# A change to a kernel

A Trainium2 kernel in raw Bass. Each change is traced through the code before it is run; then its result is given, and at the end why.

## The inputs

From the reference program:

~~~python
D_MODEL = 1024
BATCH = 1
SEQ = 256
DEPTH = 1
HEAD_DIM = 64
N_Q_HEADS = 8
N_KV_HEADS = 2
Q_PER_KV = N_Q_HEADS // N_KV_HEADS
ATTN_WIDTH = N_Q_HEADS * HEAD_DIM
KV_WIDTH = N_KV_HEADS * HEAD_DIM
WINDOW = 128
ATTN_BLOCK = WINDOW
ROPE_THETA = 10000.0
CONV_WIDTH = D_MODEL - ATTN_WIDTH
CONV_K = 3
IN_PROJ_WIDTH = ATTN_WIDTH + 2 * KV_WIDTH + 3 * CONV_WIDTH
SPLITS = (ATTN_WIDTH, ATTN_WIDTH + KV_WIDTH, ATTN_WIDTH + 2 * KV_WIDTH,
          ATTN_WIDTH + 2 * KV_WIDTH + CONV_WIDTH, ATTN_WIDTH + 2 * KV_WIDTH + 2 * CONV_WIDTH)
PEER_HEADS = 8
PEER_KEYS = 128
PEER_EXPERTS = PEER_KEYS * PEER_KEYS
PEER_TOPK = 16
PEER_QDIM = 256
PEER_HALF = PEER_QDIM // 2
PEER_CHUNK = 128
N_MOD = 6
EPS = 1e-6
NEG = -1e30
N_META = 16
S5_WIDTH = D_MODEL // 2
S5_GROUP = 16
S5_GROUPS = S5_WIDTH // S5_GROUP
S5_STATE = 64
DT_MIN = 1e-3
DT_MAX = 1e-1
M_HEADS = 4
M_DK = D_MODEL // 8
M_DV = D_MODEL // 4
M_QK_WIDTH = M_HEADS * M_DK
M_V_WIDTH = M_HEADS * M_DV
M_CHUNK = 64
def setup_inputs(seed=0):
    out = dict(first_inputs(seed))
    for name, value in second_inputs(seed + 1).items():
        if name != "x":
            out[name + "_2"] = value
    return out
def setup_inputs(seed=0):
    import zlib
    import numpy as np
    out = dict(_drawn_inputs(seed))
    spreads = {}
    factors = {'norm1_g': 6.857,
     'q_norm_g': 8.0,
     'k_norm_g': 8.0,
     'sinks': 64.0,
     'attn_out_g': 8.0,
     'conv_out_g': 8.0,
     'norm2_g': 8.0,
     'peer_wq': 3.906,
     'peer_subkeys': 3.933,
     'peer_u': 4.337,
     'peer_v': 3.873,
     'qk_conv_b_2': 8.0,
     's5_lambda_re_2': 64.0,
     's5_lambda_im_2': 58.248,
     's5_log_dt_2': 60.952,
     's5_b_re_2': 64.0,
     's5_b_im_2': 64.0,
     's5_c_re_2': 64.0,
     's5_c_im_2': 64.0,
     'm_norm_g_2': 7.803,
     'ln1_b_2': 2.681,
     'b_up_2': 4.607,
     'ln2_b_2': 2.759}
    for name, (base, spread) in spreads.items():
        noise = np.random.default_rng([zlib.crc32(name.encode()), seed]).standard_normal(out[name].shape)
        drawn = base * np.exp(spread * noise) if base else spread * noise
        out[name] = __import__('jax').numpy.asarray(drawn.astype(out[name].dtype))
    for name, factor in factors.items():
        out[name] = (out[name] * factor).astype(out[name].dtype)
    return out
~~~

## The kernel

This version passes the check below. Parts that the changes do not touch are left out, as marked.

~~~python
from contextlib import ExitStack
import math
import numpy as np
import concourse.bass as bass
from concourse import mybir
ALU = mybir.AluOpType
ACT = mybir.ActivationFunctionType
F32 = mybir.dt.float32
U32 = mybir.dt.uint32
I32 = mybir.dt.int32
X = mybir.AxisListType.X
P = 128
D = 1024
KD = D // P
SEQ = 256
TT = SEQ // P
META = 16
# ... lines 18 to 30 left out
HP = 2 * HEADS
S5G, S5H, S5P = 32, 16, 64
SI = S5G * S5P // P
MH, DK, DV = 4, 128, 256
# ... lines 35 to 45 left out
STEPS = 8
WINOGRAD = 7
PRODUCT_BANK = {1: 0, 2: 1, 3: 2, 5: 3, 7: 4, 6: 5, 4: 6}
LAST_BANK = 7
UP_PLACE = {1: (0, 0), 6: (0, 1), 2: (1, 0), 5: (1, 1), 3: (2, 0), 7: (2, 1), 4: (3, 0)}
UP_BANKS = 4
# ... lines 52 to 72 stand in the diff
PACK_AT, PACK_W = {}, 0
for _name, _w in PACK:
    PACK_AT[_name] = (PACK_W, PACK_W + _w)
    PACK_W += _w
U0, Q0, K0, V0, O0, IF0, GS0, GM0 = 0, 512, 1024, 1536, 2560, 3584, 3592, 4616
def plan():
    chunks, groups, lasts = [], [], []
    def add(name, w, c, n, k0=0, kt=KD, gs=(), last=None):
        chunks.append((name, w, k0, kt, c, n))
        groups.append(list(gs))
        lasts.append(last or (gs[-1] if gs else None))
    def ada(lo, hi, summed=True):
        for i in range(lo, hi):
# ... lines 86 to 101 left out
    ada(6, 8, summed=False)
# ... lines 103 to 112 left out
    by_tile = [(nm + str(t), m) for t in range(TT) for nm in ("u", "q2", "k2") for m in range(4)]
    for nm, c in (("u", U0), ("q2", Q0), ("k2", K0)):
# ... lines 115 to 141 left out
for _i, _nm in enumerate(("u1", "q21", "k21")):
    LAST_USE[LAST_ADA + 1 + _i] = (_nm, 3)
NARROW = {("wq", _i): (0, 1) for _i in range(8, HP)}
NARROW.update({("wqb", _i): (0, 1) for _i in range(8)})
NARROW.update({("ada", _i): (0, 1) for _i in (10, 11)})
NARROW.update({("wqa", _i): (2, 3) for _i in range(4)})
NARROW.update({("ada", 2): (0, 0), ("ada", 0): (1, 1), ("ada", 3): (6, 6), ("ada", 1): (7, 7)})
# ... lines 149 to 155 stand in the diff
    for _g in _gs:
        if _g in NARROW:
            _bank = NARROW[_g][_g[1] % 2]
        else:
            _bank = _next % ACC
# ... lines 161 to 183 stand in the diff
            return ctx.enter_context(nc.sbuf_tensor(name, shape, dt))
        def sem(name):
            return ctx.enter_context(nc.semaphore(name))
        def over(ap, axis, n):
            ap = ap.unsqueeze(axis)
            shape = list(ap.shape)
# ... lines 190 to 194 left out
        hbuf = sb("hbuf", [P, TT, D])
        modr = sb("modr", [P, 6 * D])
        wk = sb("work", [P, 8704])
        G = sb("gathered", [P, GW * D])
        vec = sb("vectors", [P, 4 * D])
        pack = sb("pack", [P, PACK_W])
        ident = sb("ident", [P, P])
# ... lines 202 to 226 left out
        psum = ctx.enter_context(nc.psum_tensor("psum", [P, 8, 512], F32))
# ... lines 228 to 233 left out
        S = G[:, 3848:4872].rearrange("p (j k) -> p j k", j=QPK)
# ... lines 235 to 242 left out
        def query_part(k, lo, hi):
            if k < 2:
                return spare_u[:, 512 * k + lo:512 * k + hi]
            if k < 4:
                return hbuf[:, 0, 512 * (k - 2) + lo:512 * (k - 2) + hi]
            if k < 6:
                return vec[:, 2816 + 512 * (k - 4) + lo:2816 + 512 * (k - 4) + hi]
            if k < 7:
                return vec[:, 2048 + lo:2048 + hi]
            if hi <= 256:
                return rope_t[:, :, :, :].rearrange("p a t n -> p (a t n)")[:, lo:hi]
            return mask[:, :, :].rearrange("p b n -> p (b n)")[:, lo - 256:hi - 256]
# ... lines 255 to 260 left out
        ada_part = vec[:, 2816:3840].rearrange("p (s n) -> p s n", s=2)
        rp = wk[:, 2304:3584].rearrange("p (n a b) -> p n a b", n=2, b=HD // 2)
        A1, A2, attn_g = vec[:, 0:D], vec[:, D:2 * D], vec[:, 2 * D:2 * D + AW]
        qg, kg = vec[:, 2560:2624], vec[:, 2624:2688]
        sinks = vec[:, 2688:2696]
        shift1, scale1, gate1, shift2, scale2, gate2 = (modr[:, D * i:D * (i + 1)] for i in range(6))
# ... lines 267 to 281 left out
        rows = G[:, :].rearrange("p (s n) -> p s n", s=NU + NV)
        u_rows = rows[:, 0:NU, :]
        def v_row(e):
            k = V_AT[e]
            if k < NV:
# ... lines 287 to 293 stand in the diff
        xmeta = wk[0:META, 4096:5120]
        bc_raw = wk[:, 5120:6144].rearrange("p (s i h) -> p s i h", s=4, i=SI)
        bb = wk[:, 6144:7168].rearrange("p (s i h) -> p s i h", s=4, i=SI)
        bd = wk[:, 7168:8192].rearrange("p (s n) -> p s n", s=2)
# ... lines 298 to 306 left out
        turn_a = modr[:, 4248:4792].rearrange("p (s i n) -> p s i n", s=2, i=SI)
        bdT = modr[:, 0:1024].rearrange("p (s q n) -> p s q n", s=2, q=4)
        cd = modr[:, 1024:2048].rearrange("p (s i n) -> p s i n", s=2, i=SI)
        qk_in = modr[:, 2048:4248].rearrange("p (m n) -> p m n", m=8)
        gyT = uT[:, :, META:LEN]
        row_a = modr[0:MH, 4792:5608].rearrange("p (s n) -> p s n", s=3)
        meta_part = modr[:, 5632:6144]
# ... lines 314 to 320 left out
        num_banks = [psum[:, b:b + 2, 0:DV + 1] for b in (6, 4)]
        QW = 4 * LEN
        s5t = [wk[:, QW * i:QW * (i + 1)].rearrange("p (i n) -> p i n", i=4) for i in range(8)]
        PT = wk[:, 0:3072].rearrange("p (b h n) -> p b h n", b=3, h=MH)
# ... lines 325 to 327 left out
        m_norm, ln1_g, ln1_b = vec[:, 0:D], vec[:, D:2 * D], vec[:, 2 * D:3 * D]
        ln2_g, ln2_b = modr[:, 0:D], modr[:, D:2 * D]
# ... lines 330 to 333 left out
        up_first, up_common = (G[:, 11264 + 256 * _i:11520 + 256 * _i].rearrange("p (m n) -> p m n", m=2)
# ... lines 335 to 346 left out
        v_full = [sem(f"v_full{i}") for i in range(NV + 4 * RING)]
        S_ = {}
        def flag(name):
            if name not in S_:
                S_[name] = sem(name)
            return S_[name]
        def group_wait(eng, name, i):
            g = (name, i)
            eng.wait_ge(bank_full[GROUP_BANK[g]], GROUP_USE[g] + 1)
# ... lines 356 to 400 left out
        def read_wait(eng, name, i):
            g = (name, i)
            eng.wait_ge(bank_free[GROUP_BANK[g]], GROUP_USE[g] + 1)
        def summed_wait(eng, t):
            eng.wait_ge(flag("expert_summed"), EXPERTS * (t + 1))
        def tile_range(t):
            return (0 if t == 0 else META + P), META + (t + 1) * P
# ... lines 408 to 412 left out
        def _(sp):
            for c, (_, w, k0, kt, col, n) in enumerate(CHUNKS):
                b = BEFORE[c]
                if c == FRONT:
                    turn_wait(sp, "h1", 1, 1)
                    src = T[w].rearrange("(k p) n -> p k n", p=P)[:, :, col:col + n]
                    for lo, hi, part in ((0, 4, modr[:, 0:2 * D]), (4, 6, hbuf[:, 1, :]), (6, 8, vec[:, 0:D])):
                        sp.dma_start(part.rearrange("p (k n) -> p k n", n=n), src[:, lo:hi, :]).then_inc(
                            out_full, 16)
                    continue
                if c == LATE_QUERY:
                    sp.wait_ge(flag("conv_merged"), 2)
                    sp.wait_ge(flag("attn_normed"), 2)
                    group_wait(sp, "ada", 7)
                    src = T[w].rearrange("(k p) n -> p k n", p=P)[:, :, col:col + n]
                    for part, rows_ in ((spare_u[:, 0:D], src[:, 0:2, :]), (vec[:, 2816:3840], src[:, 4:6, :])):
                        sp.dma_start(part.rearrange("p (k n) -> p k n", n=n), rows_).then_inc(query_full, 16)
                    sp.dma_start(vec[:, 2048:2560], src[:, 6, :]).then_inc(query_full, 16)
# ... lines 431 to 434 left out
                    sp.dma_start(hbuf[:, 0, :].rearrange("p (k n) -> p k n", n=n), src[:, 2:4, :]).then_inc(
                        query_full, 16)
                    continue
                if b in LAST_USE:
# ... lines 439 to 441 left out
                    else:
                        group_wait(sp, name, i)
# ... lines 444 to 447 left out
                if c == LAST_ADA + 1:
                    turn_read_wait(sp, "sc", TT - 1, 3)
                    group_wait(sp, "ada", 11)
# ... lines 451 to 455 left out
                if c in (LAST_ADA + 1, LAST_ADA + 2):
                    sp.wait_ge(flag("expert_summed"), SPILL_DONE[SLOT[c]])
                if c == LAST_ADA + 3:
                    sp.wait_ge(flag("expert_summed"), TT * EXPERTS - LATE_LOAD)
# ... lines 460 to 462 left out
                if c == LAST_ADA + 4:
                    sp.wait_ge(flag("h0_ready"), TT)
                    for i, lo in ((0, V0), (1, O0), (2, GS0), (3, GM0)):
                        sp.dma_start(vec[:, D * i:D * (i + 1)], rowvec("b_in_2", lo, lo + D)).then_inc(
# ... lines 467 to 472 left out
        def _(pool):
# ... lines 474 to 506 left out
            def gather_u(e):
                r, k, slot = e // ROUTE, e % ROUTE, e % NU
# ... lines 509 to 515 left out
                ).then_inc(u_full[slot], 16)
            def gather_v(e):
                r, k, slot = e // ROUTE, e % ROUTE, V_AT[e]
                if V_BEFORE[e] is not None:
                    pool.wait_ge(flag("expert_summed"), V_BEFORE[e] + 1)
                elif slot >= NV:
# ... lines 522 to 524 left out
                    else:
                        group_wait(pool, *last)
# ... lines 527 to 533 left out
                ).then_inc(v_full[slot], 16)
            gather_u(0)
            for e in range(TT * EXPERTS):
                if e + 1 < TT * EXPERTS:
                    gather_u(e + 1)
                gather_v(e)
            for t in range(3):
                for n in range(2):
                    read_wait(pool, "v2", 3 * n + t)
            pool.wait_ge(flag("in_bias2"), 64)
            v_bias = vec[:, 0:D].rearrange("p (h n) -> p h n", h=MH)
# ... lines 545 to 547 left out
            for i, (nm, dst) in enumerate((("o2", otok), ("gs", gs), ("gm", gm))):
                for j in range(2 * TT):
                    read_wait(pool, nm, j)
                pool.tensor_tensor(dst, dst, over(vec[:, D * (i + 1):D * (i + 2)], 1, TT),
# ... lines 552 to 560 left out
        def _(pe):
            used = [0]
            w_out = [None, None]
            def begin_turn(*u):
# ... lines 565 to 574 stand in the diff
                        last = pe.transpose(bank[:, j * rows_:(j + 1) * rows_],
                                            src[:, k * P:(k + 1) * P], ident[0:rows_, 0:rows_])
                    last.then_inc(turned, 1)
            def next_chunk():
                c = used[0]
                used[0] += 1
                if c == FRONT:
                    pe.wait_ge(out_full, 48)
                    return lambda k, lo, hi: out_parts[k][:, lo:hi]
                if c == LATE_QUERY:
                    pe.wait_ge(query_full, 96)
                    return lambda k, lo, hi: query_part(k, lo, hi)
# ... lines 587 to 589 left out
                return lambda k, lo, hi: w[:, k, lo:hi]
            def group(name, i, lhs, rhs, kt, m, n, mid=None):
# ... lines 592 to 594 left out
                for k in range(kt):
                    last = pe.matmul(psum[0:m, bank, 0:n], lhs(k), rhs(k),
# ... lines 597 to 603 left out
            def by_feature(name, i, w, m, lo, hi):
                group(name, i, lambda k: w(k, m * P, (m + 1) * P), lambda k: featT[:, k, lo:hi],
                      KD, P, hi - lo)
            def ada(i, w=None):
                bank = begin_turn("ada", i, 0)
                row = i < 4
                if row:
                    pe.matmul(bank[0:32, :], ones[0:1, 0:32], modr[0:1, 512 * i:512 * (i + 1)],
                              start=True, stop=False)
                w = next_chunk() if w is None else w
# ... lines 614 to 626 left out
            def tile_by_tile(name, src, ready, products, turn=None, before=None):
# ... lines 628 to 634 left out
                for t in range(TT):
                    if t == 0:
                        tile(0)
                        if before:
                            pe.wait_ge(flag(before), 1)
# ... lines 640 to 648 left out
            def first_chunk(name, ready, nm):
# ... lines 650 to 652 left out
                for t in range(TT):
                    lo, hi = t * P, (t + 1) * P
# ... lines 655 to 716 left out
            def turn_rotated(t):
# ... lines 718 to 724 left out
                pe.transpose(bank[:, 0:P], qkr[:, t, AW:QKW], ident[:, :]).then_inc(turned, 1)
# ... lines 726 to 811 left out
            def second_out(ks):
# ... lines 813 to 818 left out
                if ks[-1] == 3:
# ... lines 820 to 836 left out
            transpose_tile("h2", 0, hbuf[:, 0, :], ready=(flag("h2_ready"), 1))
            turn_read_wait(pe, "h2", 0, 1)
            wq_w = {0: next_chunk()}
            for a in range(4):
                by_feature("wqa", a, wq_w[0], a, 0, P)
            pe.wait_ge(flag("in_sk"), 16)
            for a in range(4):
                read_wait(pe, "wqa", a)
# ... lines 845 to 850 left out
            for a in range(4, 8):
                by_feature("wqa", a, wq_w[1], a % 4, 0, P)
# ... lines 853 to 855 left out
            for a in range(4, 8):
                read_wait(pe, "wqa", a)
            score_step(1, 0)
            def sum_expert(e):
# ... lines 860 to 866 stand in the diff
            in2_chunks = {}
            def tile_columns(nm, t):
                if t == 0:
                    in2_chunks[nm] = next_chunk()
                lo, hi = tile_range(t)
                for m in range(4):
                    by_feature(nm + str(t), m, in2_chunks[nm], m, lo, hi)
            for e in range(EXPERTS):
                sum_expert(e)
                if e == TURN_H2:
                    transpose_tile("h2", 1, hbuf[:, 1, :], ready=(flag("h2_ready"), 2))
                if e == min(WQB_AT):
                    turn_read_wait(pe, "h2", 1, 1)
                if e in WQB_AT:
                    a = WQB_AT[e]
                    by_feature("wqb", a, wq_w[a // 4], a % 4, P, SEQ)
                if e in WQ_AT:
                    a = WQ_AT[e]
                    by_feature("wq", a, wq_w[a // 4], a % 4, 0, SEQ)
                for b, t in SCORE_AT.get(e, ()):
                    for a in range(4 * b, 4 * b + 4):
                        read_wait(pe, "wqb" if b < 2 else "wq", a)
                    score_step(b, t)
                if e in ADA_AT:
                    ada(ADA_AT[e])
# ... lines 892 to 894 left out
                if e - 4 in ADA_AT:
                    ada_sum(ADA_AT[e - 4])
                if e in LN0_AT:
                    i = LN0_AT[e]
                    bank = begin_turn("ln0", i, 0)
                    if i == 0:
# ... lines 901 to 923 stand in the diff
                for q in range(4):
                    last = pe.transpose(bank[:, q * P:(q + 1) * P], bd[:, c, q * P:(q + 1) * P],
                                        ident[:, :])
                last.then_inc(turned, 1)
            tile_columns("k2", 0)
            transpose_tile("h0", 1, hbuf[:, 1, :], ready=(flag("h0_ready"), 2))
            turn_read_wait(pe, "h0", 1, 1)
            def s5_in(q, i):
                if i == 0:
                    read_wait(pe, "u1", q)
# ... lines 934 to 940 left out
                for j in range(2):
                    lo = 32 * (2 * (i // 2) + j)
                    pe.matmul(psum[:, 6 + j, 0:LEN], bdT[lo:lo + 32, c, q, :], uT[lo:lo + 32, q, :],
                              start=True, stop=True).then_inc(flag("bu_full"), 1)
            def s5_out(q):
# ... lines 946 to 948 left out
                for i in range(4):
                    for c in range(2):
                        last = pe.matmul(psum[32 * i:32 * i + 32, 6, 0:SEQ], cd[:, c, 4 * q + i, :],
                                         s5t[2 + c][:, i, META:LEN], start=(c == 0), stop=(c == 1))
                last.then_inc(flag("y_full"), 1)
            lo1, hi1 = tile_range(1)
            for m in range(4):
                by_feature("u1", m, in2_chunks["u"], m, lo1, hi1)
            for m in range(4):
                s5_in(0, m)
                by_feature("q21", m, in2_chunks["q2"], m, lo1, hi1)
            for m in range(4):
                by_feature("k21", m, in2_chunks["k2"], m, lo1, hi1)
# ... lines 962 to 1041 left out
            for b in range(3):
                nr = META if b == 0 else P
                lo = 0 if b == 0 else META + (b - 1) * P
                for hh in range(2):
# ... lines 1046 to 1049 left out
                    first = P if b == 2 else 0
# ... lines 1051 to 1085 left out
            def up_products(n, w):
# ... lines 1087 to 1101 left out
                if n == 2:
                    for m in range(4):
                        read_wait(pe, "up", m)
                elif n > 2:
                    pe.wait_ge(flag("up_mixed"), 2 * (n - 2))
                for i, (bank, side) in UP_PLACE.items():
# ... lines 1108 to 1112 left out
                    for m in range(2):
                        at = 256 * side + P * m
# ... lines 1115 to 1157 left out
            for i, bank in enumerate((LAST_BANK, PRODUCT_BANK[1], PRODUCT_BANK[6], PRODUCT_BANK[2])):
                t, half = i // 2, i % 2
# ... lines 1160 to 1163 left out
                for k in range(4):
                    last = pe.matmul(psum[:, bank, :], ffT[:, 28 + k, t * P:(t + 1) * P],
                                     w(k, 512 * half, 512 * (half + 1)), start=(k == 0), stop=(k == 3))
                last.then_inc(flag("down_done"), 1)
        @block.scalar
        def _(act):
# ... lines 1170 to 1172 left out
            load(modr[0:1, 0:2 * D], T["ada_b"][0:2 * D].partition_broadcast(1), "in_mod")
# ... lines 1174 to 1192 left out
            def read_ada(i):
                at = ADA_ORDER.index(i)
                if at >= 2:
                    group_wait(act, "ada", ADA_ORDER[at - 2])
                read_turn(ada_part[:, ADA_ORDER.index(i) % 2, :], turn_bank("ada", i, 0), "ada", i, 0)
            act.wait_ge(flag("in_x"), 16)
            act.wait_ge(flag("consts"), 1)
            for t in range(TT):
                row_root(xres[:, t, :], t, junk_a, D, "n1_sd")
# ... lines 1202 to 1209 stand in the diff
                group_wait(act, name, i)
                src = bank_of(name, i)[0:m, 0:n]
                ins = act.activation(dst, src, func, **kw) if func else act.copy(dst, src)
                read_out(ins, name, i)
# ... lines 1214 to 1222 left out
            def head_roots(t):
                act.wait_ge(flag("qk_ss"), t + 1)
                at = slice(10 * t, 10 * t + 10)
                root(qrs[:, at], qss[:, at], HD, eps_c, "qk_sd")
# ... lines 1227 to 1234 left out
            load(modr[:, 2 * D:], rowvec("ada_b", 2 * D, 6 * D), "in_mod2")
# ... lines 1236 to 1281 left out
            def keep_rows(t):
                act.wait_ge(flag("h2_ready"), t + 1)
                act.copy(h2_rows[t], hbuf[:, t, :]).then_inc(flag("h2_kept"), 1)
# ... lines 1285 to 1297 left out
            to_features("h2", 0, 0)
# ... lines 1299 to 1315 left out
            def weigh_expert(e):
                r, k, col = e // ROUTE, e % ROUTE, e % TOPK
                act.wait_ge(flag("dot_ready"), e + 1)
                act.activation(gel[:, col:col + 1], dots[:, col:col + 1], ACT.Gelu_apprx_tanh)
                act.drain()
                if e in (0, TOPK) or (k == 0 and r):
                    act.wait_ge(flag("gate_ready"), route_step(e) + 1)
# ... lines 1323 to 1331 stand in the diff
                at = t if at is None else at
                act.activation(sd[0:rows_, t:t + 1], mv[0:rows_, at, 1:2], ACT.Sqrt,
                               bias=ln_eps_c[0:rows_, :]).then_inc(flag(name + "_sd"), 1)
            def read_columns(nm, t, m):
                lo, hi = tile_range(t)
                if nm == "u":
                    dst = uT[:, m, lo:hi]
                else:
                    dst = qk_in[:, (0 if nm == "q2" else 4) + m, 3 + lo:3 + hi]
                at = 4 * ("u", "q2", "k2").index(nm) + m
                group_wait(act, nm + str(t), m)
                read_out(act.activation(dst, bank_of(nm + str(t), m)[:, 0:hi - lo], ACT.Identity,
                                        bias=pk("b_uqk")[:, at:at + 1]), nm + str(t), m)
            for e in range(EXPERTS):
                weigh_expert(e)
                if e == TURN_H2 + 4:
                    to_features("h2", 1, P)
                if e - 1 in WQB_AT:
                    read_queries("wqb", WQB_AT[e - 1], 1)
                if e - 1 in WQ_AT:
                    a = WQ_AT[e - 1]
                    group_wait(act, "wq", a)
                    src = bank_of("wq", a)[:, 0:SEQ].rearrange("p (t n) -> p t n", t=TT)
                    read_out(act.copy(qpT[:, :, a, :], src), "wq", a)
                for b, t in SCORE_AT.get(e - 1, ()):
# ... lines 1357 to 1366 stand in the diff
                if e == 18:
                    softmax_exp(2)
                if e % ROUTE == 12 and e > ROUTE:
# ... lines 1370 to 1393 stand in the diff
                    act.activation(sinv, thk, ACT.Sin).then_inc(flag("s5_tab"), 1)
                if e == 117:
                    turn_tables()
            for c in range(2):
# ... lines 1398 to 1400 left out
            for m in range(4):
                read_columns("k2", 0, m)
            to_features("h0", 1, META + P)
            def s5_read(q, i):
                if q and i == 0:
                    act.wait_ge(flag("bu_taken"), q)
                for j in range(2):
                    act.wait_ge(flag("bu_full"), 8 * q + 2 * i + j + 1)
                    act.copy(s5t[6 + i % 2][:, 2 * (i // 2) + j, :],
                             psum[:, 6 + j, 0:LEN]).then_inc(flag("bu_read"), 1)
            for m in range(4):
                read_columns("u", 1, m)
            for m in range(4):
                s5_read(0, m)
                read_columns("q2", 1, m)
            for m in range(4):
                read_columns("k2", 1, m)
# ... lines 1418 to 1425 left out
            def read_value(i):
                n, t = i // 3, i % 3
                m = META if t == 0 else P
                group_wait(act, "v2", i)
                src = bank_of("v2", i)[0:m, :].rearrange("p (h n) -> p h n", h=2)
                read_out(act.copy(vals_of[0:m, t, 2 * n:2 * n + 2, :], src), "v2", i)
            def read_meta_parts(n):
                if n:
                    group_wait(act, "v2", 3 * (n - 1))
# ... lines 1435 to 1515 left out
            def square(n):
                sl = ffT[:, 4 * n:4 * n + 4, :]
                act.drain()
                act.activation(sl, sl, ACT.Square).then_inc(flag("ff_ready"), 1)
# ... lines 1520 to 1522 left out
            for n in range(1, 8):
                act.wait_ge(flag("up_full"), UP_BANKS * (n - 1) + 1)
                act.copy(up_first, psum[:, UP_BANKS * (n % 2), 0:256].rearrange("p (m n) -> p m n", m=2)).then_inc(
# ... lines 1526 to 1532 left out
            act.copy(first_kept, psum[:, PRODUCT_BANK[1], :]).then_inc(flag("first_kept"), 1)
# ... lines 1534 to 1536 left out
        def _(dve):
            def tt(o, a, b, op):
                return dve.tensor_tensor(o, a, b, op)
# ... lines 1540 to 1578 left out
            def add_mod(i):
                group_wait(dve, "ada", i)
                if i == 4:
                    dve.wait_ge(flag("in_mod2"), 16)
                sl = modr[:, 512 * i:512 * (i + 1)]
                read_out(tt(sl, sl, bank_of("ada", i), ALU.add), "ada", i)
# ... lines 1585 to 1589 left out
            for half in range(2):
                sl = slice(512 * half, 512 * (half + 1))
                group_wait(dve, "ada", 2 + half)
# ... lines 1593 to 1597 left out
                group_wait(dve, "ada", half)
                dve.drain()
                tt(hbuf[:, 0, sl], hbuf[:, 0, sl], bank_of("ada", half), ALU.add).then_inc(
# ... lines 1601 to 1603 left out
            def modulated(t, gain, shift, name):
                stt(hbuf[:, t, :], xres[:, t, :], rs[:, t:t + 1], gain, ALU.mult, ALU.mult)
                dve.drain()
                tt(hbuf[:, t, :], hbuf[:, t, :], shift, ALU.add).then_inc(flag(name), 1)
            dve.wait_ge(flag("in_vec"), 16 * 3)
            dve.wait_ge(flag("rope_tab"), 1)
            for t in range(TT):
                read_wait(dve, "q1", t)
                read_wait(dve, "kv1", t)
                at = slice(10 * t, 10 * t + 10)
# ... lines 1614 to 1643 left out
            def gate_convolution(m):
                read_wait(dve, "cc", m)
                group_wait(dve, "cu", m)
                sl = hp[:, m, 2:2 + SEQ]
# ... lines 1648 to 1656 left out
            def finish_convolution():
                dve.drain()
                for m in range(CT):
                    group_wait(dve, "cb", m)
# ... lines 1661 to 1738 left out
            def residual(t, n):
                i = TT * n + t
                group_wait(dve, "out1", i)
# ... lines 1742 to 1745 left out
                sl = xres[:, t, 512 * n:512 * (n + 1)]
# ... lines 1747 to 1752 left out
            group_wait(dve, "ada", 9)
            turn_read_wait(dve, "P", 1, 3)
            turn_wait(dve, "ada", 7, 0)
            dve.tensor_copy(ada_part[:, 1, :], turn_bank("ada", 7, 0)).then_inc(turn_read, 1)
# ... lines 1757 to 1760 left out
            tt(hbuf[:, 0, :], hbuf[:, 0, :], shift2, ALU.add).then_inc(flag("h2_ready"), 1)
            attention_norm(1)
            def route_piece(n, i):
                r = 0 if n < 2 else n - 1
                h0, h1 = (n, n + 1) if n < 2 else (0, 2)
# ... lines 1766 to 1784 left out
                elif i == 5:
# ... lines 1786 to 1788 left out
                    dve.tensor_copy(ids_f.rearrange("p h s k -> p (h s) k")[:, 2 * h0:2 * h1, :],
                                    ids_u[:, 2 * h0:2 * h1, :])
# ... lines 1791 to 1802 left out
                elif i == 10:
                    for h in heads:
                        dve.max_index(pos_u[:, h, 8:16], top[:, h, 8:16], cand[:, h, :])
                    dve.tensor_copy(rsm[:, h0:h1].unsqueeze(2), top[:, hs, 0:1])
                elif i == 11:
                    tt(top[:, hs, :], top[:, hs, :], over(rsm[:, h0:h1], 2, TOPK),
# ... lines 1809 to 1814 left out
                elif i in (13, 16):
                    oh = onehot.rearrange("p (n a) -> p n a", a=TOPK)[:, cols, :]
                    tt(oh, over(ab_f[:, (i - 13) // 3, cols], 2, TOPK),
                       over(iota16[:, :], 1, TOPK * (h1 - h0)), ALU.is_equal)
                elif i in (14, 17):
                    oh4 = onehot.rearrange("p (h j a) -> p h j a", h=2, a=TOPK)[:, hs]
                    tt(oh4, oh4, over(ids_f[:, hs, (i - 14) // 3, :], 2, TOPK), ALU.mult)
                elif i in (15, 18):
                    oh = onehot.rearrange("p (n a) -> p n a", a=TOPK)[:, cols, :]
                    dve.tensor_reduce(pick[:, (i - 15) // 3, cols], oh, X, ALU.add)
# ... lines 1825 to 1838 stand in the diff
                    dve.wait_ge(flag("h2_kept"), t + 1)
                dve.wait_ge(u_full[slot], 16 * (e // NU + 1))
                if e >= TOPK:
                    dve.wait_ge(flag("diag_full"), e - TOPK + 1)
                dve.tensor_tensor_reduce(u_rows[:, slot, :], u_rows[:, slot, :], h2_rows[t], 1.0,
# ... lines 1844 to 1858 stand in the diff
            residual(1, 0)
            def variance(src, t, name, rows_=P, at=None):
                at = t if at is None else at
                if src is not None:
                    for half in range(2):
                        dve.bn_stats(bn[0:rows_, t, half, :], src[:, 512 * half:512 * (half + 1)])
                dve.drain()
                dve.bn_aggr(mv[0:rows_, at, :], bn[0:rows_, t, :, :]).then_inc(flag(name + "_var"), 1)
            def normalise(dst, src, t, g, b, name, ready=None, rows_=P, at=None):
                at = t if at is None else at
                dve.drain()
                stt(dst, src, mv[0:rows_, at, 0:1], g, ALU.subtract, ALU.mult)
                inverse_root(name, t, rows_)
                last = stt(dst, dst, rs[0:rows_, t:t + 1], b)
                if ready:
                    last.then_inc(flag(ready), 1)
            def read_sum(t):
# ... lines 1876 to 1882 stand in the diff
                tt(xres[:, t, :], xres[:, t, :], peer_out, ALU.add)
                dve.drain()
                variance(xres[:, t, :], t, "l0")
                normalise(hbuf[:, t, :], xres[:, t, :], t, ln0_g, ln0_b, "l0", "h0_ready")
            def first_tile_input(i):
                if i == 0:
                    tt(xres[:, 0, :], xres[:, 0, :], peer_out, ALU.add)
                elif i == 1:
                    turn_read_wait(dve, "ln0", 3, 0)
                    for half in range(2):
                        dve.bn_stats(bn[0:META, 1, half, :], xmeta[:, 512 * half:512 * (half + 1)])
                elif i == 2:
                    for half in range(2):
                        dve.bn_stats(bn[:, 0, half, :], xres[:, 0, 512 * half:512 * (half + 1)])
                    dve.bn_aggr(mv[0:META, TT, :], bn[0:META, 1, :, :]).then_inc(flag("me_var"), 1)
                elif i == 3:
                    dve.bn_aggr(mv[:, 0, :], bn[:, 0, :, :]).then_inc(flag("l0_var"), 1)
                elif i == 4:
                    stt(xmeta, xmeta, mv[0:META, TT, 0:1], ln0_g[0:META, :], ALU.subtract, ALU.mult)
                elif i == 5:
                    stt(hbuf[:, 0, :], xres[:, 0, :], mv[:, 0, 0:1], ln0_g, ALU.subtract, ALU.mult)
                elif i == 6:
                    dve.wait_ge(flag("me_sd"), 1)
                    dve.reciprocal(rs[0:META, 1:2], sd[0:META, 1:2])
                    dve.wait_ge(flag("l0_sd"), 1)
                    dve.reciprocal(rs[:, 0:1], sd[:, 0:1])
                elif i == 7:
                    stt(xmeta, xmeta, rs[0:META, 1:2], ln0_b[0:META, :]).then_inc(flag("meta_ready"), 1)
                elif i == 8:
                    stt(hbuf[:, 0, :], hbuf[:, 0, :], rs[:, 0:1], ln0_b).then_inc(flag("h0_ready"), 1)
# ... lines 1913 to 1915 left out
            def s5_argument_piece(i):
                if i == 0:
                    dve.wait_ge(flag("s5_dt_exp"), 1)
                    tt(lr, lre, s5_dt[:, :], ALU.mult)
                    tt(th, lim, s5_dt[:, :], ALU.mult)
                    tt(n2, lre, lre, ALU.mult)
                    tt(tb, lim, lim, ALU.mult)
                elif i == 1:
                    tt(n2, n2, tb, ALU.add)
                    turns_of(s5k, th, 0)
                    dve.drain()
                    dve.tensor_copy(ta, s5k)
                    dve.drain()
                    stt(thk, ta, -C1, th)
                elif i == 2:
                    dve.reciprocal(n2, n2)
                    reduced_rest(thk, ta)
                elif i == 3:
                    turns_of(s5k, th, 1)
                    dve.drain()
                    dve.tensor_copy(ta, s5k)
                    dve.drain()
                    stt(thc, ta, -C1, th)
                elif i == 4:
                    reduced_rest(thc, ta, 1).then_inc(flag("s5_args"), 1)
# ... lines 1941 to 2015 left out
            def table_piece(q, i):
                a, b = (s5t[2], s5t[3]) if q == 0 else (s5t[4], s5t[5])
                r = slice(4 * q, 4 * q + 4)
                def prod(o, ca, cb):
                    tt(o.rearrange("p i (a b) -> p i a b", b=16), over(turn_a[:, ca, r, :], 3, 16),
                       over(turn_b[cb][:, r, :], 2, 17), ALU.mult)
                if i == 0:
                    if q == 0:
                        dve.wait_ge(flag("turn_tab"), 1)
                    prod(a, 0, 0)
                elif i == 1:
                    prod(b, 1, 1)
                elif i == 2:
                    tt(s5t[0], a, b, ALU.subtract)
                elif i == 3:
                    prod(a, 1, 0)
                elif i == 4:
                    prod(b, 0, 1)
                elif i == 5:
                    tt(s5t[1], a, b, ALU.add)
            for e in range(EXPERTS):
                dot_expert(e)
                if e == 0:
                    residual(1, 1).then_inc(flag("x1_ready"), 1)
                if e == 5:
                    inverse_root("n2", 1)
# ... lines 2042 to 2065 stand in the diff
            dve.memset(qk_in[:, :, 0:3], 0.0)
            dve.memset(cd, 0.0)
            dve.drain()
            cre, cim = (bc_raw[:, s, :, :] for s in (2, 3))
# ... lines 2070 to 2075 left out
            def tables(q):
                for i in range(6):
                    table_piece(q, i)
# ... lines 2079 to 2108 left out
            def s5_y(q):
                dve.wait_ge(flag("y_full"), q + 1)
                stt(gyT[:, q, :], gyT[:, q, :], pk("s5_d")[:, q:q + 1],
                    psum[:, 6, 0:SEQ]).then_inc(flag("y_read"), 1)
# ... lines 2113 to 2138 left out
            for m in range(4):
                read_wait(dve, "q21", m)
                read_wait(dve, "k21", m)
# ... lines 2142 to 2160 left out
            parts = [PT[0:META, 0, :, :], PT[:, 1, :, :], PT[:, 2, :, P:SEQ]]
# ... lines 2162 to 2165 left out
            for b in (1, 2):
                sl = PT[:, b, :, (b - 1) * P:b * P]
# ... lines 2168 to 2184 left out
            for t in range(TT):
                for hh in range(2):
                    at = slice(MH * t + 2 * hh, MH * t + 2 * hh + 2)
# ... lines 2188 to 2224 left out
            for t in range(TT):
                for n in range(2):
                    i = TT * n + t
                    sl = slice(512 * n, 512 * (n + 1))
                    group_wait(dve, "mo", i)
# ... lines 2230 to 2233 left out
            def residual(src, t, half):
                sl = slice(512 * half, 512 * (half + 1))
# ... lines 2236 to 2239 left out
            for t in range(TT):
                for n in range(2):
                    i = TT * n + t
                    group_wait(dve, "wo", i)
# ... lines 2244 to 2333 left out
            def product(i):
                dve.wait_ge(flag("product_full"), LAST_PRODUCTS.index(i) + 1)
# ... lines 2336 to 2359 left out
            for t in range(TT):
                for half in range(2):
                    sl = slice(512 * half, 512 * (half + 1))
# ... lines 2363 to 2422 left out
~~~

## The check

Each version is built for the chip and then run in the instruction-level simulator with its race detector on. The run must end, and the outputs must be finite and agree with the reference within bounds. A version can fail by a data race, a semaphore race, a deadlock, NaN or inf, wrong values, a read of memory that it has not written, or a refusal by the build. The simulator fills memory that was never written with NaN and refuses most reads of bytes that still belong to an earlier tile. The race detector takes semaphore waits and drains, with what follows from them, as order. Queue order serves between TensorE's matmuls and transposes, except in the row-tile case below; on another engine it does not order a compute instruction's write after an earlier compute instruction's read, whatever the distance. It also counts as data races, when nothing orders them, two engines on one PSUM bank and 32-partition quadrant, reads included; two matmuls from different row tiles of one tiling mode into one bank and quadrant; and two Pool instructions in which different Q7 cores both read or both write the same 16 partitions, the cores being counted from each operand's start partition. A wait on an engine's compute instruction covers its earlier compute instructions. Most reads of SBUF or PSUM bytes last written under another tensor's name are refused, padding included.

## Change 1, to the kernel above

~~~diff
--- before.py
+++ after.py
@@ -52,21 +52,26 @@
 LAST_PRODUCTS = (1, 6, 2, 5, 3, 7, 4)
 NU = 5
 NV = 7
-SPILL = {2: (62, 246), 1: (62, 146), 0: (62, 146)}
+SPILL = {2: (62, 246), 1: (62, 168), 0: (62, 168)}
 ACC = 4
 ROUTE = 2 * TOPK
 EXPERTS = HEADS * TOPK
 H2_BANK = (6, 0)
-SUM_BANK = 2
 TURN_H2 = 6
 SPILL_LAST = {2: ("turn", ("ada", 11, 0)), 1: ("group", ("wqb", 7)), 0: ("group", ("wq", 11))}
+ND, MORE_DIAG = 8, 76
 WQB_AT = {11: 0, 13: 1, 15: 2, 16: 3, 30: 4, 32: 5, 34: 6, 36: 7}
 WQ_AT = {18: 8, 21: 9, 24: 10, 27: 11, 40: 12, 43: 13, 46: 14, 49: 15}
 SCORE_AT = {28: [(2, 0), (2, 1)], 38: [(0, 1), (1, 1)], 51: [(3, 0), (3, 1)]}
 ADA_AT = {58: 11}
 GATE_SUM_AT = 54
 LATE_LOAD = 5
-LN0_AT = {96: 0, 98: 1, 100: 2, 102: 3}
+READ_LAG = 6
+META_AT = 43
+H0_AT = (50, 51)
+U0_AT = {58: 0, 62: 1, 66: 2, 70: 3}
+Q20_AT = {76: 0, 80: 1, 84: 2, 88: 3}
+LN0_AT = {84: 0, 88: 1, 92: 2, 96: 3}
 ADA_ORDER = (2, 0, 3, 1, 4, 5, 8, 9, 6, 7, 10, 11)
 PACK = [("c", KD), ("conv_w", 3 * CT), ("conv_g", CT), ("b_uqk", 12), ("qk_w", 32), ("qk_b", 8),
         ("lam_re", SI), ("lam_im", SI), ("s5_d", 4), ("b_up", FF // P)]
@@ -149,7 +154,7 @@
 for _i in range(TT):
     NARROW.update({("q1", _i): (2, 3), ("kv1", _i): (0, 1)})
 for _i in range(4):
-    NARROW.update({("u0", _i): (6, 7), ("q20", _i): (6, 7), ("k20", _i): (0, 1)})
+    NARROW.update({("u0", _i): (2, 3), ("q20", _i): (2, 3), ("k20", _i): (0, 1)})
 GROUP_BANK, GROUP_USE = {}, {}
 _next, _uses = 0, [0] * 8
 for _gs in GROUPS:
@@ -161,23 +166,23 @@
             _next += 1
         GROUP_BANK[_g], GROUP_USE[_g] = _bank, _uses[_bank]
         _uses[_bank] += 1
-def place_v():
+def rotate(first, more):
     at, before, turn = [], [], []
     last, uses = {}, {}
     for e in range(TT * EXPERTS):
-        open_ = list(range(NV))
-        for r in sorted(SPILL):
-            lo, hi = SPILL[r]
-            if lo <= e < hi:
-                open_ += [NV + 4 * r + j for j in range(4)]
-        slot = min(open_, key=lambda k: (last.get(k, -1), k))
-        at.append(slot)
-        before.append(last.get(slot))
-        turn.append(uses.get(slot, 0))
-        last[slot], uses[slot] = e, uses.get(slot, 0) + 1
+        places = first + [k for lo, hi, ks in more if lo <= e < hi for k in ks]
+        k = min(places, key=lambda k: (last.get(k, -1), k))
+        at.append(k)
+        before.append(last.get(k))
+        turn.append(uses.get(k, 0))
+        last[k], uses[k] = e, uses.get(k, 0) + 1
     return at, before, turn
-V_AT, V_BEFORE, V_TURN = place_v()
+V_AT, V_BEFORE, V_TURN = rotate(list(range(NV)), [(lo, hi, range(NV + 4 * r, NV + 4 * r + 4))
+                                                  for r, (lo, hi) in sorted(SPILL.items())])
 SPILL_DONE = {r: 1 + max(e for e in range(TT * EXPERTS) if (V_AT[e] - NV) // 4 == r) for r in SPILL}
+D_AT, D_BEFORE, _ = rotate(list(range(ND)), [(MORE_DIAG, TT * EXPERTS, range(ND, 2 * ND))])
+def sum_bank(e):
+    return 2 if e < EXPERTS else 6
 def build(nc, T, out):
     with ExitStack() as ctx:
         def sb(name, shape, dt=F32):
@@ -287,7 +292,8 @@
                 return rows[:, NU + k, :]
             return ring[:, (k - NV) // 4, D * ((k - NV) % 4):D * ((k - NV) % 4 + 1)]
         h2_rows = [psum[:, b:b + 2, :].rearrange("p b n -> p (b n)") for b in H2_BANK]
-        diag = modr[:, 0:D].rearrange("p (s n) -> p s n", s=8)
+        diag = [modr[:, P * i:P * (i + 1)] for i in range(ND)]
+        diag += [vec[:, 2 * D + P * i:2 * D + P * (i + 1)] for i in range(ND)]
         peer_out = modr[:, D:2 * D]
         gate_part = peer_out[:, 0:512]
         ln0_g, ln0_b = vec[:, 0:D], vec[:, D:2 * D]
@@ -565,10 +571,10 @@
                 if turn_no[u] >= 2:
                     pe.wait_ge(turn_read, turn_no[u] - 1)
                 return turn_bank(*u)
-            def transpose_tile(name, t, src, rows_=P, ready=None):
-                for q in range(2):
+            def transpose_tile(name, t, src, rows_=P, ready=None, parts=(0, 1)):
+                for q in parts:
                     bank = begin_turn(name, t, q)
-                    if ready and q == 0:
+                    if ready and q == parts[0]:
                         pe.wait_ge(*ready)
                     for j in range(4):
                         k = 4 * q + j
@@ -860,7 +866,7 @@
                 pe.wait_ge(v_full[V_AT[e]], 16 * (V_TURN[e] + 1))
                 pe.wait_ge(flag("diag_full"), e + 1)
                 for half in range(2):
-                    mm = pe.matmul(psum[:, SUM_BANK + half, :], diag[:, e % 8, :],
+                    mm = pe.matmul(psum[:, sum_bank(e) + half, :], diag[D_AT[e]],
                                    v_row(e)[:, 512 * half:512 * (half + 1)],
                                    start=(e % EXPERTS == 0), stop=(e % EXPERTS == EXPERTS - 1))
                 mm.then_inc(flag("expert_summed"), 1)
@@ -901,23 +907,23 @@
                         pe.wait_ge(flag("in_ln0"), 48)
                     pe.matmul(bank, ones[0:1, :], vec[0:1, 512 * i:512 * (i + 1)],
                               start=True, stop=True).then_inc(turned, 1)
-            pe.wait_ge(flag("sum_read"), 1)
             for e in range(EXPERTS):
                 sum_expert(EXPERTS + e)
-                if e == 40:
+                if e == META_AT:
                     transpose_tile("meta", 0, xmeta, rows_=META, ready=(flag("meta_ready"), 1))
-                    transpose_tile("h0", 0, hbuf[:, 0, :], ready=(flag("h0_ready"), 1))
+                if e in H0_AT:
+                    transpose_tile("h0", 0, hbuf[:, 0, :], ready=(flag("h0_ready"), 1),
+                                   parts=(H0_AT.index(e),))
+                if e == min(U0_AT):
+                    pe.wait_ge(flag("sum_read"), 1)
                     turn_read_wait(pe, "h0", 0, 1)
-                if e == 44:
                     in2_chunks["u"] = next_chunk()
-                if e in (44, 46, 48, 50):
-                    m = (e - 44) // 2
-                    by_feature("u0", m, in2_chunks["u"], m, *tile_range(0))
-                if e == 60:
+                if e in U0_AT:
+                    by_feature("u0", U0_AT[e], in2_chunks["u"], U0_AT[e], *tile_range(0))
+                if e == min(Q20_AT):
                     in2_chunks["q2"] = next_chunk()
-                if e in (60, 62, 64, 66):
-                    m = (e - 60) // 2
-                    by_feature("q20", m, in2_chunks["q2"], m, *tile_range(0))
+                if e in Q20_AT:
+                    by_feature("q20", Q20_AT[e], in2_chunks["q2"], Q20_AT[e], *tile_range(0))
             pe.wait_ge(flag("bd_ready"), 1)
             for c in range(2):
                 bank = begin_turn("bd", c, 0)
@@ -1202,8 +1208,8 @@
             act.wait_ge(flag("rope_reduced"), 1)
             act.activation(rope_t[:, 0:2, :, :], rope_t[:, 0:2, :, :], ACT.Sin).then_inc(
                 flag("rope_tab"), 1)
-            def to_features(name, t, lo, width=P):
-                for q in range(2):
+            def to_features(name, t, lo, width=P, parts=(0, 1)):
+                for q in parts:
                     src = turn_bank(name, t, q)[:, 0:4 * width].rearrange("p (j n) -> p j n", j=4)
                     read_turn(featT[:, 4 * q:4 * q + 4, lo:lo + width], src, name, t, q)
             def read_group(dst, name, i, n=512, m=P, func=None, **kw):
@@ -1323,9 +1329,11 @@
                 act.activation(wgt[:, col:col + 1], gel[:, col:col + 1], ACT.Copy,
                                scale=expert_gate[:, r % 2, k:k + 1])
                 act.drain()
-                if e >= 8:
-                    act.wait_ge(flag("expert_summed"), e - 7)
-                act.activation(diag[:, e % 8, :], ident[:, :], ACT.Copy,
+                if D_BEFORE[e] is not None:
+                    act.wait_ge(flag("expert_summed"), D_BEFORE[e] + 1)
+                elif D_AT[e] >= ND:
+                    group_wait(act, "ada", 11)
+                act.activation(diag[D_AT[e]], ident[:, :], ACT.Copy,
                                scale=wgt[:, col:col + 1]).then_inc(flag("diag_full"), 1)
             def ln_root(t, name, rows_=P, at=None):
                 act.wait_ge(flag(name + "_var"), t + 1)
@@ -1357,10 +1365,11 @@
                     read_scores(b, t)
                 if e - 3 in ADA_AT:
                     read_ada(ADA_AT[e - 3])
-                if e - 1 in LN0_AT:
-                    i = LN0_AT[e - 1]
+                if e - READ_LAG in LN0_AT:
+                    i = LN0_AT[e - READ_LAG]
                     read_turn(vec[:, 512 * i:512 * (i + 1)], turn_bank("ln0", i, 0), "ln0", i, 0)
-                if e == 70:
+                if e == 92:
+                    read_wait(act, "ada", 11)
                     keep_rows(1)
                 if e == 6:
                     softmax_exp(1)
@@ -1370,24 +1379,25 @@
                     softmax_exp(e // ROUTE + 2)
             for e in range(EXPERTS):
                 weigh_expert(EXPERTS + e)
-                if e == 26:
+                if e == 29:
                     act.wait_ge(flag("me_var"), 1)
                     act.activation(sd[0:META, 1:2], mv[0:META, TT, 1:2], ACT.Sqrt,
                                    bias=ln_eps_c[0:META, :]).then_inc(flag("me_sd"), 1)
                     ln_root(0, "l0")
-                if e == 41:
+                if e == META_AT + READ_LAG:
                     to_features("meta", 0, 0, META)
-                    to_features("h0", 0, META)
-                if e in (45, 47, 49, 51):
-                    read_columns("u", 0, (e - 45) // 2)
-                if e in (61, 63, 65, 67):
-                    read_columns("q2", 0, (e - 61) // 2)
+                if e - READ_LAG in H0_AT:
+                    to_features("h0", 0, META, parts=(H0_AT.index(e - READ_LAG),))
+                if e - READ_LAG in U0_AT:
+                    read_columns("u", 0, U0_AT[e - READ_LAG])
+                if e - READ_LAG in Q20_AT:
+                    read_columns("q2", 0, Q20_AT[e - READ_LAG])
                 if e % ROUTE == 12 and e < 3 * ROUTE:
                     softmax_exp(4 + e // ROUTE + 2)
-                if e == 76:
+                if e == 68:
                     act.wait_ge(flag("in_dt"), 16)
                     act.activation(s5_dt[:, :], s5_dt[:, :], ACT.Exp).then_inc(flag("s5_dt_exp"), 1)
-                if e == 94:
+                if e == 88:
                     act.wait_ge(flag("s5_args"), 1)
                     act.activation(mag, lr, ACT.Exp)
                     act.activation(cosv, thc, ACT.Sin)
@@ -1825,14 +1835,17 @@
                 elif i == 19:
                     stt(expert_idx[:, r % 2, cols], pick[:, 0, cols], float(KEYS),
                         pick[:, 1, cols]).then_inc(flag("idx_ready"), 1)
+                elif i == 20:
                     dve.wait_ge(flag("top_exp"), n + 1)
                     dve.tensor_reduce(rsm[:, 2 + h0:2 + h1], top[:, hs, :], X, ALU.add)
-                elif i == 20:
+                elif i == 21:
                     dve.reciprocal(rsm[:, 2 + h0:2 + h1], rsm[:, 2 + h0:2 + h1])
-                elif i == 21:
+                elif i == 22:
                     tt(expert_gate[:, r % 2, cols].rearrange("p (h k) -> p h k", k=TOPK), top[:, hs, :],
                        over(rsm[:, 2 + h0:2 + h1], 2, TOPK), ALU.mult).then_inc(flag("gate_ready"), 1)
-            ROUTE_PIECES, FIRST_NEXT = 22, 6
+            ROUTE_PIECES, FIRST_NEXT = 23, 6
+            PIECE_AT = {k: k for k in range(20)}
+            PIECE_AT.update({27: 20, 28: 21, 29: 22})
             def dot_expert(e):
                 slot, col, t = e % NU, e % TOPK, e // EXPERTS
                 if e % EXPERTS == 0:
@@ -1844,15 +1857,15 @@
                                          0.0, ALU.mult, ALU.add, dots[:, col:col + 1])
                 dve.drain().then_inc(flag("dot_ready"), 1)
                 r, k = e // ROUTE, e % ROUTE
-                if e < ROUTE_PIECES // 2:
-                    route_piece(1, 2 * e)
-                    dve.drain()
-                    route_piece(1, 2 * e + 1)
+                if e < (ROUTE_PIECES + 1) // 2:
+                    for i in range(2 * e, min(2 * e + 2, ROUTE_PIECES)):
+                        dve.drain()
+                        route_piece(1, i)
                 if 0 <= e - FIRST_NEXT < ROUTE_PIECES:
                     dve.drain()
                     route_piece(2, e - FIRST_NEXT)
-                if r and r + 1 < STEPS and k < ROUTE_PIECES:
-                    route_piece(r + 2, k)
+                if r and r + 1 < STEPS and k in PIECE_AT:
+                    route_piece(r + 2, PIECE_AT[k])
             for i in range(ROUTE_PIECES):
                 route_piece(0, i)
                 dve.drain()
@@ -1876,7 +1889,8 @@
                 summed_wait(dve, t)
                 for half in range(2):
                     sl = slice(512 * half, 512 * (half + 1))
-                    last = tt(peer_out[:, sl], psum[:, SUM_BANK + half, :], gate2[:, sl], ALU.mult)
+                    last = tt(peer_out[:, sl], psum[:, sum_bank(EXPERTS * t) + half, :], gate2[:, sl],
+                              ALU.mult)
                 last.then_inc(flag("sum_read"), 1)
             def second_input(t):
                 dve.drain()
@@ -2042,24 +2056,26 @@
                     modulated(1, A2, shift2, "h2_ready")
                 if e == GATE_SUM_AT + 6:
                     add_mod(10)
-                if e - 10 in ADA_AT:
-                    add_mod(ADA_AT[e - 10])
+                if e - 24 in ADA_AT:
+                    add_mod(ADA_AT[e - 24])
             for e in range(EXPERTS):
                 dot_expert(EXPERTS + e)
-                if e == 1:
+                if e == 14:
                     read_sum(0)
-                if ROUTE_PIECES <= e < ROUTE_PIECES + 9:
-                    first_tile_input(e - ROUTE_PIECES)
-                if 88 <= e < 93:
-                    s5_argument_piece(e - 88)
+                if 21 <= e < 27:
+                    first_tile_input(e - 21)
+                if 40 <= e < 43:
+                    first_tile_input(e - 34)
+                if 80 <= e < 85:
+                    s5_argument_piece(e - 80)
                 if 96 <= e < 100:
                     s5_factor_piece(e - 96)
                 if 100 <= e < 116:
                     s5_angle_piece(e - 100)
                 if 116 <= e < 120:
                     s5_matrix_piece(e - 116)
-                if 120 <= e < 126:
-                    table_piece(0, e - 120)
+                if 122 <= e < 128:
+                    table_piece(0, e - 122)
             read_sum(1)
             second_input(1)
             dve.memset(vtok[:, :, :, DV:DV + 1], 1.0)
~~~

### Trace

1. Hunks in order.
- Constants: `SPILL` for ring slots 0 and 1 ends at 168 instead of 146. `sum_bank(e)` replaces `SUM_BANK`. `ND`, `MORE_DIAG`, `READ_LAG` and the tile-1 schedule tables are new.
- `NARROW`: u0 and q20 move from banks 6, 7 to banks 2, 3.
- `rotate` replaces `place_v` and also produces `D_AT` and `D_BEFORE`.
- `diag` becomes 16 blocks: 8 in modr[0:1024] and 8 in vec[2048:3072].
- PE: `parts` in the transposes, the new sum bank, the `sum_read` wait moved to e=58 of tile 1, and new positions.
- ACT: `parts`, the diag waits, `keep_rows(1)` at 92, reads 6 experts later, s5 exp at 68 and s5 functions at 88.
- DVE: the route has 23 pieces with the last three at k=27 to 29; `add_mod(11)` at 82, `read_sum(0)` at 14, input pieces at 21-26 and 40-42, s5 arguments at 80-84, tables at 122-127.

2. V rotation. The new function keeps the old selection: least `last.get(k,-1)`, then least k. Ring ranges NV+4r to NV+4r+3 match. `SPILL_DONE` for slots 0 and 1 is at most 168. SP waits for it before the u and q2 weights, and PE takes u at global expert 186, after its own 168 increments. Slot 2 keeps 246, and chunk LAST_ADA+3 waits for 251. No cycle.

3. Diag rotation. For e=0..7 the slots are unused and `D_BEFORE` is None. For e=8..75, the previous user is e-8, so ACT waits `expert_summed` >= e-7. At e=76..83, slots 8..15 are new and ACT takes `group_wait(act, "ada", 11)`. At e=84 the oldest user is 68, so the wait is 69. After that the distance is 16. PE reads the same `diag[D_AT[e]]` after `diag_full` e+1.

4. Who holds vec[2048:3072] at e=76? attn_g, gains and sinks serve attention, before the expert loop. Query parts 4 and 6 lie there, part 4 only partly, last used by PE at e=49 at the latest. ada_part covers 2816:3840, its slot 1 read by the sum for ada 11 issued at e=62. The ada-11 completion covers earlier PE instructions; `dot_ready` covers earlier DVE reads. LN0 writes only vec[0:2048]. The next printed DMA into vec waits `h0_ready` 2, after `summed_wait(dve, 1)`. This closes for the printed users.

5. Tile 1 sums in banks 6, 7. h2_rows[0] occupied these. Does the matmul for expert 128 start while DVE reads expert 127? PE waits `diag_full` 129, ACT waits `dot_ready` 129, and that increment is on a DVE drain after dot 128. Closed. h2_rows[1] is in banks 0, 1, so DVE reading rows and PE summing touch different banks. The expert group still starts with start=True at e%128==0 in both 6 and 7.

6. Removal of the early `sum_read` wait. Tile 0's sum stays in banks 2, 3 until `read_sum(0)` at tile-1 e=14. The first new PE write to 2 or 3 is u0 at e=58, and `pe.wait_ge(flag("sum_read"), 1)` stands before it. DVE at 14 waits `expert_summed` 128, which needs diag 128 and none after it. No cycle, and no bank conflict.

7. u0 banks: m=0..3 at 58, 62, 66, 70 in 2, 3, 2, 3; ACT reads at 64, 68, 72, 76. m=2 at PE 66 needs the read at ACT 64. q20 at 76 needs the read at 72, and q20 m=3 at 88 is read at 94. Every needed read precedes on ACT any diag that PE must still produce a release for. `GROUP_USE` counts u0, q20, then k20, then the tile-1 groups, as issued.

8. Transposes. Meta parts issue at 43; ACT reads both at 49. h0 part 0 at 50 needs meta part 0 read, and part 1 at 51 needs meta part 1. ACT reads them at 56 and 57, and PE waits for h0 part 1 at 58. Turn order is unchanged. LN0: PE 84, 88, 92, 96 and ACT 90, 94, 98, 102; the turn at 92 needs the read at 90. Closed.

9. `keep_rows(1)` writes banks 0, 1 at ACT 92. `add_mod(11)` reads bank 1 at DVE 82, and ACT now has `read_wait(act, "ada", 11)`. `add_mod(10)` at DVE 60 precedes it, which covers bank 0. DVE 82 needs diag 67, so no loop; `h2_kept` 2 is wanted only at dot 128.

10. Are banks 6, 7 free for `s5_in` after tile 1? `read_sum(1)` reads them on DVE, then `second_input(1)` raises `h0_ready` 2. PE waits for it in `transpose_tile("h0", 1, ...)`, before `s5_in`. k20 goes to 0, 1 after `sum_expert(255)`, whose diag implies the last dot read. Closed.

11. Route pieces. Step n=1 runs 0..22 over e=0..11; at e=11 only piece 22, then piece 5 of n=2 with a drain between. Piece 22 reads top and rsm and runs before piece 5. Piece 20 of n=1 at e=10 waits for ACT's exp at 6; n=2's at e=26 waits for 18; later ones at k=27 wait for ACT k=12, within DVE's lead of 16. The gate arrives at k=29, before the next route. Pieces 27 to 29 keep drains before them. The last overwrite of expert_gate[r%2] follows `diag_full` e-15, so the older slot's reads are over.

12. First-tile pieces: i=0..5 at 21..26, i=6..8 at 40..42. `me_var` at 23 and `l0_var` at 24 feed ACT 29, which feeds DVE 40. meta_ready comes at 41 and h0_ready at 42; PE wants them at 43 and 50. Each piece is separated by the drain in `dot_expert`. `peer_out` is written at 14, read at 21.

13. s5: exp at ACT 68, arguments at DVE 80..84, functions at ACT 88, factors from 96. Arguments now coincide with route pieces 16..19, and pieces 20..22 come at 91..93. Could their scratch share bytes? The layouts of lr, th, mag and the route buffers are left out, so nothing printed shows an overlap. Table pieces i=0..5 at 122..127 write wk[0:4352], after the meta transpose of 43 and the last route piece of 93.

14. Weighing: no fault is established by the printed lines. The riskiest new access is the tile-1 sum into banks 6, 7 over h2_rows[0], closed by `pe.wait_ge(flag("diag_full"), e + 1)` through `dot_ready`. The remaining doubt is the unseen s5 scratch. The forecast is a pass.

Verdict before the run: it passes the check (chance of passing: 77 in 100).

### Result

The version passed the check. It also gave the right result on a Trainium2 chip.

## Why change 1 passed

A near version failed with a data race:

~~~text
PsumBankConflict: PSUM bank conflict (core 0): Activation WRITE(psum) and the earlier PE WRITE(psum) both use PSUM bank 1, partitions 0-31, and nothing orders them: the earlier instruction is PE instruction #754 and engine Activation is only synchronized with PE instructions through #753.
Prior Instruction I-3419 :  PE Matmult wait:S[bank_free1]>=17 out=[dt.float32@psum_set+512:[[4096, 128], [1, 512]]] in=[dt.float32@vectors_set+3328:[[4096, 128], [1, 512]], dt.float32@quarter_rows_set:[[128, 128], [1, 128]]] start_tensor_calc=True stop_tensor_calc=True tile_size=(128, 128) tile_position=(0, 0)  update:S[bank_full1]++1
[cut]
~~~

From that version to this one:

~~~diff
--- before.py
+++ after.py
@@ -1369,5 +1369,6 @@
                     i = LN0_AT[e - READ_LAG]
                     read_turn(vec[:, 512 * i:512 * (i + 1)], turn_bank("ln0", i, 0), "ln0", i, 0)
-                if e == 70:
+                if e == 92:
+                    read_wait(act, "ada", 11)
                     keep_rows(1)
                 if e == 6:
~~~

The most delicate spot is `keep_rows(1)`, which writes `h2_rows[1]` over PSUM banks 0 and 1. Bank 1 also holds the ada 11 sum, which PE writes after `sum_expert(62)` and which DVE now reads in `add_mod(11)` at e=82, because of `e - 24 in ADA_AT`. This version runs the copy at e=92 behind `read_wait(act, "ada", 11)`. That wait needs DVE's read, and the read needs PE's sum.

The near version copied at e == 70 with no such wait. ACT's diag wait there is `expert_summed` 63, which covers PE through expert 62. The ada 11 matmul comes next, which fits "synchronized with PE instructions through #753" against #754. Its operand `vectors_set+3328` is slot 1 of `ada_part`, and its output is bank 1. The ACT writer is not quoted, but the copy in `keep_rows(1)` writes bank 1, and it is the only instruction that the diff moves. Even behind PE, nothing would have ordered that copy against DVE's read at 82, and it could have destroyed the sum before the read (not run).

In the kernel before change 1, the copy also stood at 70, but `add_mod(11)` ran at 68, and ACT's `dot_ready` wait for 71 covered it. The deciding rule is the check's one on two engines in one bank and quadrant. The Trainium skill's PSUM page states the same hazard for the chip.

The trace in hindsight. The forecast was right. Step 9 decided it: `keep_rows(1)` at 92, `add_mod(11)` at 82 and the new `read_wait` are the places that the near version's message turns on. Step 14 ranked the tile-1 sum in banks 6 and 7 as riskiest; that order does hold through `dot_ready` 129, but the near version broke at the access of step 9. Steps 4 and 13 rested partly on left-out lines: other users of `vec` and the s5 and route scratch. The pass settles both doubts for the simulator, and the correct chip result agrees.

To carry over. When a change delays the reader of a PSUM sum, find the next writer of that bank on any engine, and check that its waits cover both the matmul that made the sum and the moved read.
